# A change to a kernel

A Trainium2 kernel in raw Bass. Each change is traced through the code before it is run; then its result is given, and at the end why.

## The inputs

From the reference program:

~~~python
D_MODEL = 1024
BATCH = 1
SEQ = 512
DEPTH = 1
EPS = 1e-6
NEG_INF = -1e30
FORCE_SCORE = 1e4
N_BRANCH = 3
GMLP_WIDTH = 1024
GMLP_GROUPS = 4
GMLP_GROUP_DIM = GMLP_WIDTH // GMLP_GROUPS
GMLP_CHUNK = 128
NSA_HEADS = 16
NSA_KV_GROUPS = 4
NSA_HEAD_DIM = 64
NSA_HPG = NSA_HEADS // NSA_KV_GROUPS
NSA_Q_WIDTH = NSA_HEADS * NSA_HEAD_DIM
NSA_KV_WIDTH = NSA_KV_GROUPS * NSA_HEAD_DIM
CMP_BLOCK = 32
CMP_STRIDE = 16
CMP_HIDDEN = 256
SEL_BLOCK = 64
SEL_TOP_N = 16
WINDOW = 512
NSA_Q_CHUNK = 64
RNN_WIDTH = 1024
RNN_HEADS = 16
RNN_HEAD_DIM = RNN_WIDTH // RNN_HEADS
CONV_WIDTH = 4
LRU_C = 8.0
D_FF = -(-8 * D_MODEL // (3 * 256)) * 256
IN_SPLITS = (GMLP_WIDTH, GMLP_WIDTH, NSA_Q_WIDTH, 6 * NSA_KV_WIDTH, N_BRANCH * NSA_HEADS, RNN_WIDTH, RNN_WIDTH, N_BRANCH * D_MODEL)
D_IN = sum(IN_SPLITS)
DEPTH_2 = 2
HEAD_DIM = 64
N_HEADS_A = 8
N_HEADS_B = 8
N_KV_HEADS_B = 2
DILATED_BRANCHES = ((128, 1), (512, 4), (2048, 16))
WINDOW_B = 128
REL_BUCKETS = 32
RWKV_HEAD = 64
def setup_inputs(seed=0):
    out = dict(first_inputs(seed))
    for name, value in second_inputs(seed + 1).items():
        if name != "x":
            out[name + "_2"] = value
    return out
def setup_inputs(seed=0):
    import zlib
    import numpy as np
    out = dict(_drawn_inputs(seed))
    spreads = {}
    factors = {'gmlp_ln_b': 2.707,
     'nsa_pe_k': 8.0,
     'rnn_ba': 4.947,
     'rnn_bx': 3.595,
     'attn_sink_2': 8.0,
     'rk_gn_w_2': 2.744,
     'rk_gn_b_2': 6.57,
     'rk_w1_2': 6.127,
     'rk_w2_2': 5.954}
    for name, (base, spread) in spreads.items():
        noise = np.random.default_rng([zlib.crc32(name.encode()), seed]).standard_normal(out[name].shape)
        drawn = base * np.exp(spread * noise) if base else spread * noise
        out[name] = __import__('jax').numpy.asarray(drawn.astype(out[name].dtype))
    for name, factor in factors.items():
        out[name] = (out[name] * factor).astype(out[name].dtype)
    return out
~~~

## The kernel

This version passes the check below. Parts that the changes do not touch are left out, as marked.

~~~python
import math
import numpy as np
import concourse.bass as bass
from concourse import mybir
F32 = mybir.dt.float32
F32R = mybir.dt.float32r
BF16 = mybir.dt.bfloat16
ALU = mybir.AluOpType
ACT = mybir.ActivationFunctionType
AX = mybir.AxisListType
P = 128
S = 512
# ... lines 13 to 29 left out
CH = 64
NCH = S // CH
# ... lines 32 to 78 left out
    def at(self, *event):
        if self.counting:
            return self.values.get(event)
        return self.values[event]
# ... lines 83 to 85 left out
    def wait_ge(self, mark):
        if mark is None or self.signals.counting:
            return
        sem, value = mark
        if self.met.get(sem.name, 0) < value:
            self.met[sem.name] = value
            self.e.wait_ge(sem, value)
    def up(self, name, *events, by=1):
        s = self.signals
        s.counts[name] = s.counts.get(name, 0) + by
        self.newest = (s.semaphore(name), s.counts[name])
        for event in events:
            s.values[event] = self.newest
        return self.newest[0], by
# ... lines 100 to 109 left out
def memory(nc, I, out):
    g = Core()
    g.I, g.out, g.sig = I, out, Signals(nc)
    g.at = g.sig.at
    base = -(-nc.sbuf_base // 64) * 64
    g.psum = [nc.alloc_psum_tensor(f"bank{i}", [P, 512], F32) for i in range(4)]
    g.psum_pair = nc.alloc_psum_tensor("banks4_5", [P, 1024], F32)[:, :]
    g.psum += [g.psum_pair[:, 0:512], g.psum_pair[:, 512:1024]]
    g.psum += [nc.alloc_psum_tensor(f"bank{i}", [P, 512], F32) for i in range(6, 8)]
    g.bank_of, g.bank_last, g.turn, g.rotating = {}, {}, 0, ROT
    def area(name, at, n, dtype=F32):
# ... lines 121 to 154 left out
    g.vec, at = {}, 0
# ... lines 156 to 264 left out
        at = W0 + layer * 2 * NB * S
# ... lines 266 to 270 left out
    R = Core()
    g.R = R
    a = Shelf("rwkv", W0, 3 * NB * S + 4 * S)
    R.kv = a.take(2 * NB * S).rearrange("p (a b s) -> p a b s", a=2, s=S)
    R.rT = a.take3(NB, S)
    R.kT, R.vT = R.kv[:, 0], R.kv[:, 1]
    R.hT = R.vT
    R.lw, R.la = a.take(S), a.take(S)
    R.tg = a.take3(2, S)
    W3 = W0 + a.size
    R.mixes = [pair(f"mix{j}", W3 + 2 * j * NB * S, NB * S) for j in range(2)]
    a = Shelf("rwkv_in", W3 + 4 * NB * S, 48 + 3 * S)
    R.own = a.take(48)
    R.raw = [a.take(S) for _ in range(3)]
    R.small = pair("mix_small", W3 + 4 * NB * S + a.size, 3 * S)
    R.kept = three(x_area, S)
    R.AR = [g.slots[(PIECE0["w_ro"] + (j + 1) % 3) % RING].rearrange("p (d c a t) -> p d c a t", d=2, a=2, t=CH) for j in range(3)]
    R.BR = [x_area[:, 2048 * j:2048 * (j + 1)].rearrange("p (a u t) -> p a u t", a=2, t=CH) for j in range(2)]
    a = Shelf("scan_a", SLOT0, 3 * UNIT)
    R.LK = a.take(2048).rearrange("p (a u t) -> p a u t", a=2, t=CH)
    R.X = a.take3(2 * NCH, CH)
    lows = [area(f"scan_low{j}", SLOT0 + 3 * UNIT + (SPLIT0["w_ro"] + j) % 3 * UNIT, UNIT) for j in range(3)]
    R.Y, R.XT = three(lows[0], CH), [three(q, CH) for q in lows[1:]]
    a = Shelf("scan_head", W3 + 2 * NB * S, 2 * NB * S)
    R.eye, R.centre = a.take(CH), a.take(CH)
    R.rm = a.take(S)
    R.wd = [a.take3(2, P) for _ in range(2)]
    R.halves = a.take(48)
    R.w0h, R.a0h, R.ka2, R.omka = R.halves[:, 0:16], R.halves[:, 16:32], R.halves[:, 32:40], R.halves[:, 40:48]
    R.kkh = a.take(8)
    R.kk = a.take(S)
    R.sg, R.ta, R.kd = (a.take3(2, S) for _ in range(3))
    R.e1 = a.take(1056)
    ed = [R.e1[:, 522 * d:522 * d + 522] for d in range(2)]
    R.e0 = three(R.e1[:, 0:1044], 522)[:, :, 1:521].rearrange("p d (c t) -> p d c t", t=65)[:, :, :, 0:CH]
    R.e1s = [three(ed[0][:, 2:522], 65)[:, :, 0:CH], three(ed[1][:, 0:520], 65)[:, :, 0:CH]]
    R.wcs = [a.take3(2, NCH) for _ in range(3)]
    R.BB, R.KB = (a.take3(2, S) for _ in range(2))
    a = Shelf("scan_b", W3, 2 * NB * S)
    R.LM = [a.take3(2 * NCH, CH) for _ in range(2)]
    R.G1, R.TBK = [a.take3(2 * NCH, CH) for _ in range(2)], [a.take3(4 * NCH, CH) for _ in range(2)]
    R.TB, R.TK = [q[:, 0:2 * NCH] for q in R.TBK], [q[:, 2 * NCH:4 * NCH] for q in R.TBK]
    a = Shelf("scan_c", W3 + 4 * NB * S, END - W3 - 4 * NB * S)
    R.wg = [a.take3(2, P) for _ in range(2)]
    R.lm = a.take(2 * 6 * CH).rearrange("p (d l a) -> p d l a", d=2, l=6)
    R.mM = a.take(4 * CH).rearrange("p (d a t) -> p d a t", d=2, a=2)
    assert 48 <= a.top - 16 * CH and a.top <= 48 + 3 * S
    R.TV = [a.take3(NCH, CH) for _ in range(2)]
    R.U, R.SA, R.Sb, R.Sw = (a.take3(2, CH) for _ in range(4))
    R.oS, R.sq = a.take3(2, S), a.take(S)
    R.ys = pair("rwkv_y", W0, NB * S)
# ... lines 322 to 328 left out
    R.t = outcome("rwkv_out", ("w_ro",), NB, "mlp1", "w_m110", rwkv_out, rwkv_gains, g.M[1].hs)
# ... lines 330 to 334 left out
def bank(g, pe, key, i=None):
# ... lines 336 to 371 left out
def gemm_steps(name, kt, blocks):
    last = GROUP_END[GROUP_OF[name]]
    for nb in blocks:
# ... lines 375 to 381 left out
        yield "block", nb
        yield from late
def token_steps(name, sets):
    last = GROUP_END[GROUP_OF[name]]
    for n in range(sets):
        for k in range(1, NB, 2):
            s = SPLIT0[name] + (n * NB + k) // 2 + 3
            if k == NB - 1:
                for qt in range(QT):
                    yield "block", (n, qt)
# ... lines 392 to 443 left out
def out_steps(name, kt, last):
    for f in range(2 * kt):
# ... lines 446 to 448 left out
        if f == kt - 1 or (f == 2 * kt - 1 and not last):
            for q in range(QT):
                yield "block", (f // kt, q)
# ... lines 452 to 753 left out
    L, I = g.L1, g.I
# ... lines 755 to 846 left out
    L, I = g.L1, g.I
# ... lines 848 to 984 left out
    at = 0
# ... lines 986 to 1000 left out
    for qt, at in score_blocks(i):
# ... lines 1002 to 1004 left out
    for qt, at in score_blocks(i):
# ... lines 1006 to 1014 left out
        for kt, at in weight_blocks(i):
# ... lines 1016 to 1025 left out
    for kt, at in weight_blocks(i):
# ... lines 1027 to 1075 left out
        for qt, at in score_blocks(i):
# ... lines 1077 to 1116 left out
        for qt, at in score_blocks(i):
# ... lines 1118 to 1187 left out
        at = j * NB + nb
# ... lines 1189 to 1320 left out
    L, I = g.L1, g.I
# ... lines 1322 to 1575 left out
        at = half_of(half)
# ... lines 1577 to 1580 left out
    A, I = g.A, g.I
# ... lines 1582 to 1609 left out
    for qt, at in attn_blocks(n, i):
# ... lines 1611 to 1619 left out
        for kt, at in attn_blocks(n, i):
# ... lines 1621 to 1629 left out
    for kt, at in attn_blocks(n, i):
# ... lines 1631 to 1703 left out
        for qt, at in attn_blocks(n, i):
# ... lines 1705 to 1859 left out
    return cols(g.R.mixes[WIDE[c][1]], k) if c in WIDE else cols(g.R.small, k % 3)
def mix_sum(g, c, k):
    return g.R.raw[k % 3] if c in WIDE else g.R.kept[:, k, :]
def pe_side_gemm(g, pe, name, blocks, part, ready, after=None):
# ... lines 1864 to 1893 left out
    R, m = g.R, 8 * c + k
# ... lines 1895 to 1898 left out
        before = (c, k - 3) if k >= 3 else ({2: 0, 3: 2}.get(c), (6, 7, 5)[k])
# ... lines 1900 to 1911 left out
        before = (c, k - 3) if k >= 3 else ({4: 1, 5: 4}.get(c), (6, 7, 5)[k])
# ... lines 1913 to 1916 left out
    R, m = g.R, 8 * c + k
# ... lines 1918 to 1942 left out
    R = g.R
# ... lines 1944 to 1978 left out
    R = g.R
# ... lines 1980 to 2018 left out
    R, I = g.R, g.I
# ... lines 2020 to 2041 left out
def pe_heads(pe, out, left, right, start=True, stop=True, cross=0):
    for h in range(2):
        rows, to = slice(64 * h, 64 * h + 64), slice(64 * (h ^ cross), 64 * (h ^ cross) + 64)
        m = pe.e.matmul(out[to], left[rows], right[rows], start=start, stop=stop, skip_group_check=True)
    return m
# ... lines 2047 to 2050 left out
def pe_quarter(pe, out, left, right, frm, to, start=True, stop=True):
    rows, into = slice(64 * frm, 64 * frm + 64), slice(64 * to, 64 * to + 64)
    return pe.e.matmul(out[into], left[rows], right[rows], start=start, stop=stop, skip_group_check=True)
def block(ps, n):
    return ps[:, n * CH:(n + 1) * CH]
def pe_to_pairs(g, pe, key, left, right):
    banks = [bank(g, pe, key + (h,)) for h in range(2)]
    for u in range(2 * NCH):
        for h in range(2):
            m = pe_quarter(pe, block(banks[h], u // 2), left[:, u, :], right[:, u, :], h, u % 2)
    m.then_inc(*pe.up("pe_inverse", ("filled", key + (0,)), ("filled", key + (1,))))
def pe_to_heads(g, pe, key, left, right, cross=0):
    banks = [bank(g, pe, key + (j,)) for j in range(2)]
    for u in range(2 * NCH):
        for h in range(2):
            n = slot(u // NCH, u % NCH, h)
            m = pe_quarter(pe, block(banks[u % 2], u // 2), left[:, n, :], right(n), u % 2, h ^ cross)
    m.then_inc(*pe.up("pe_inverse", ("filled", key + (0,)), ("filled", key + (1,))))
def pe_last_turned(g, pe, key, left, right):
    banks = [bank(g, pe, key + (d,)) for d in range(2)]
    for u in range(2 * NCH):
        m = pe_heads(pe, block(banks[u // NCH], u % NCH), left[:, u, :], right[:, u, :], cross=1)
    m.then_inc(*pe.up("pe_inverse", ("filled", key + (0,)), ("filled", key + (1,))))
def pe_turned_pairs(g, pe, key, src):
    banks = [bank(g, pe, key + (j,)) for j in range(2)]
    for n in range(NCH):
# ... lines 2077 to 2093 left out
    R = g.R
# ... lines 2095 to 2113 left out
def act_head(g, act, b):
    R = g.R
# ... lines 2116 to 2129 left out
    act.e.activation(R.kk, R.kk, ACT.Exp, scale=-0.5).then_inc(*act.up("act_head", ("kk_inverse", b)))
    yield
    for d in range(2):
        at = slice(8 * d + b, 8 * d + b + 1)
# ... lines 2134 to 2145 left out
    act.e.activation(R.kd, R.ta, ACT.Identity, scale=R.ka2[:, b:b + 1], bias=R.omka[:, b:b + 1]).then_inc(*act.up("act_head", ("kd_factor", b)))
# ... lines 2147 to 2150 left out
    if b >= 3:
        act.wait_ge(g.at("advanced", b - 3))
# ... lines 2153 to 2161 left out
    act.e.activation(R.sg, R.sg, ACT.Exp, scale=DECAY).then_inc(*act.up("act_head", ("e2", b)))
    yield
def dve_head(g, dve, b):
    R = g.R
# ... lines 2166 to 2200 left out
    if b >= 3:
        dve.wait_ge(g.at("advanced", b - 3))
    elif b == 0:
        first_rows_free(g, dve)
    for d in range(2):
        dve.e.scalar_tensor_tensor(R.AR[b % 3][:, d, :, 0, :], chunks(R.kk), -2.0, R.e0[:, d], ALU.mult, ALU.mult).then_inc(
# ... lines 2207 to 2216 left out
def pool_head(g, pool, b):
    R = g.R
    if b >= 3:
        pool.wait_ge(g.at("advanced", b - 3))
    elif b == 0:
        first_rows_free(g, pool)
    for d in range(2):
        pool.wait_ge(g.at("e1", b, d))
        pool.e.tensor_tensor(R.AR[b % 3][:, d, :, 1, :], chunks(R.rT[:, b, :]), R.e1s[d], ALU.mult).then_inc(
            *pool.up("pool_head", ("rho", b)))
        yield
def pe_rows(g, pe, b):
    R = g.R
    for d in range(2):
# ... lines 2231 to 2233 left out
        for src, ps in zip((R.BB, R.KB), banks):
            for n in range(NCH // 2):
# ... lines 2236 to 2240 left out
    for c in range(NCH):
        for h in range(2):
            m = pe_quarter(pe, block(banks[h], c // 2), R.vT[:, b, c * CH:(c + 1) * CH], R.centre, h, c % 2)
# ... lines 2244 to 2251 left out
def act_rows(g, act, b):
    R, o = g.R, b % 2
    if b >= 2:
        act.wait_ge(g.at("advanced", b - 2))
    for d in range(2):
        for e in range(2):
            key = ("tbk", b, d, e)
            drain_copy(g, act, key, (R.TB, R.TK)[e][o][:, 8 * d:8 * d + 8, :], packed(filled(g, act, key)[:, :]), key)
            yield
    for h in range(2):
        key = ("tv", b, h)
        drain_copy(g, act, key, by_two(R.TV[o], h), packed(filled(g, act, key)[:, 0:256]), key)
    yield
def dve_rows(g, dve, b):
    R = g.R
# ... lines 2267 to 2275 left out
def pe_middle(g, pe, b):
    R, o = g.R, b % 2
    AR, XT = R.AR[b % 3], R.XT[o]
    for d in range(2):
# ... lines 2280 to 2283 left out
        for q in range(2):
            banks = [bank(g, pe, ("products", b, d, q, h)) for h in range(2)]
            for e, src in enumerate((R.BB, R.KB)):
                for c in range(4 * q, 4 * q + 4):
                    right = AR[:, d, c].rearrange("p a t -> p (a t)")
                    at = (2 * e + c // 2 % 2) * P
                    for h in range(2):
                        m = pe_quarter(pe, banks[h][:, at:at + P], src[:, d, c * CH:(c + 1) * CH], right, h, c % 2)
            m.then_inc(*pe.up("pe_products", ("filled", ("products", b, d, q, 0)), ("filled", ("products", b, d, q, 1))))
            yield
    for d in range(2):
        ps = bank(g, pe, ("x", b, 0, d))
        pe.wait_ge(g.at("xt", b, 0, d))
        for c in range(NCH):
            m = pe_heads(pe, ps[:, c * CH:(c + 1) * CH], XT[:, 8 * d + c, :], R.eye)
        m.then_inc(*pe.up("pe_inverse", ("filled", ("x", b, 0, d))))
        yield
    for name, left, right in (("y", R.LM[1], R.X), ("x", XT, R.Y)):
        for d in range(2):
# ... lines 2303 to 2308 left out
            for u in range(8 * d, 8 * d + 8):
                m = pe_heads(pe, ps[:, u % 8 * CH:(u % 8 + 1) * CH], left[:, u, :], right[:, u, :])
            m.then_inc(*pe.up("pe_inverse", ("filled", (name, b, 1, d))))
            yield
    for level in range(2, 6):
# ... lines 2314 to 2320 left out
        if level == 3:
# ... lines 2322 to 2324 left out
            pe_to_heads(g, pe, ("g1", b), R.LK[:, 1], lambda n: R.TV[o][:, n % 8, :], cross=1)
# ... lines 2326 to 2329 left out
        if level < 5:
            pe_to_pairs(g, pe, ("x", b, level), XT, R.Y)
        else:
            pe_last_turned(g, pe, ("xt", b, level), R.Y, XT)
        yield
def act_middle(g, act, b):
    R, o = g.R, b % 2
# ... lines 2337 to 2341 left out
            k = key + (j,)
            drain_copy(g, act, k, place(j), packed(filled(g, act, k)[:, :]), k)
            yield
    if b >= 2:
        act.wait_ge(g.at("advanced", b - 2))
    for level in range(2):
        for d in range(2):
            whole("x", R.X, d, level)
            yield
    for level in range(1, 6):
        if 1 < level < 5:
            yield from both(("x", b, level), lambda j: by_two(R.X, j))
        yield from both(("xt", b, level), lambda j: R.XT[o][:, 8 * j:8 * j + 8, :])
        if level == 2:
            yield from both(("g1", b), lambda j: by_two(R.G1[o], j))
def dve_middle(g, dve, b):
    R, o = g.R, b % 2
    for d in range(2):
        for q in range(2):
            if b:
                dve.wait_ge(g.at("masked", b - 1, 5, d))
                for j in range(2):
                    dve.wait_ge(g.at("filled", ("g1", b - 1, j)))
            if b >= 2:
                dve.wait_ge(g.at("advanced", b - 2))
            for h in range(2):
                key = ("products", b, d, q, h)
                u = slice(8 * d + 4 * q + h, 8 * d + 4 * q + 4, 2)
                prod = filled(g, dve, key)[:, :].rearrange("p (e n a t) -> p a e n t", e=2, n=2, a=2)
                for a, dst in ((0, R.LK), (1, R.BR[o])):
                    mask = R.mM[:, d, a, :].unsqueeze(1).unsqueeze(1).broadcast_to((P, 2, 2, CH))
                    dve.e.tensor_tensor(dst[:, :, u, :], prod[:, a], mask, ALU.mult).then_inc(
                        *dve.up("dve_middle", ("masked_products", b, d), ("drained", key)))
                    if a == 0:
                        dve.mark("masked_first", b, d)
                yield
    for d in range(2):
        ps = packed(filled(g, dve, ("y", b, 1, d))[:, :])
        dve.e.tensor_tensor(R.Y[:, 8 * d:8 * d + 8, :], ps, R.eye.unsqueeze(1).broadcast_to((P, NCH, CH)), ALU.add).then_inc(
            *dve.up("dve_middle", ("y", b, 1, d), ("drained", ("y", b, 1, d))))
        yield
    for level in range(2, 6):
        for j in range(2):
            key = ("y", b, level, j)
            dve.e.tensor_tensor(by_two(R.Y, j), packed(filled(g, dve, key)[:, :]), R.eye.unsqueeze(1).broadcast_to((P, NCH, CH)),
                                ALU.add).then_inc(*dve.up("dve_middle", key, ("drained", key)))
            yield
def pool_middle(g, pool, b):
    R, o = g.R, b % 2
    def masked(level, d):
        u = slice(8 * d, 8 * d + 8)
        if level >= 2:
            for j in range(2):
                pool.wait_ge(g.at("filled", ("y", b, level - 2, j)) if level > 2 else g.at("xt", b, 0, d))
        pool.e.tensor_tensor(R.LM[level % 2][:, u, :], R.LK[:, 0, u, :], R.lm[:, d, level, :].unsqueeze(1).broadcast_to((P, NCH, CH)),
                             ALU.mult).then_inc(*pool.up("pool_middle", ("masked", b, level, d)))
    for d in range(2):
        u = slice(8 * d, 8 * d + 8)
        pool.wait_ge(g.at("masked_first", b, d))
        if b:
            for j in range(2):
                pool.wait_ge(g.at("filled", ("y", b - 1, 5, j)))
        masked(0, d)
        yield
        pool.wait_ge(pool.newest)
        if b >= 2:
            pool.wait_ge(g.at("advanced", b - 2))
        pool.e.tensor_tensor(R.XT[o][:, u, :], R.LM[0][:, u, :], R.eye.unsqueeze(1).broadcast_to((P, NCH, CH)), ALU.add).then_inc(
            *pool.up("pool_middle", ("xt", b, 0, d)))
        yield
    for level in range(1, 6):
        for d in range(2):
            masked(level, d)
            yield
def pe_advance(g, pe, b):
    R, o = g.R, b % 2
    AR, BR, XT, G1, TB, TK, TV = R.AR[b % 3], R.BR[o], R.XT[o], R.G1[o], R.TB[o], R.TK[o], R.TV[o]
    before, answer, change = ([g.psum[4 + k][:, j * CH:(j + 1) * CH] for k in range(2)] for j in range(3))
    O = [g.psum[6 + d] for d in range(2)]
    for i in range(NCH):
# ... lines 2422 to 2434 stand in the diff
        if i:
            pe.wait_ge(g.at("u", b, i))
        else:
            for j in range(2):
                pe.wait_ge(g.at("g1", b, j))
                pe.wait_ge(g.at("xt", b, 5, j))
                pe.wait_ge(g.at("tv", b, j))
            for d in range(2):
                pe.wait_ge(g.at("tbk", b, d, 0))
# ... lines 2444 to 2465 stand in the diff
    steps = g.psum_pair.rearrange("p (k x) -> p k x", k=2)
    before, answer, change = (steps[:, :, j * CH:(j + 1) * CH] for j in range(3))
    dve.wait_ge(g.at("wc", b))
    for i in range(NCH):
        if i:
            dve.wait_ge(g.at("filled", ("as", b, i)))
            dve.e.tensor_tensor(R.U, before, R.G1[o][:, i:2 * NCH - i:2 * NCH - 1 - 2 * i, :], ALU.add).then_inc(
                *dve.up("dve_advance", ("u", b, i)))
            if i < NCH - 1:
                dve.wait_ge(g.at("state", b, i - 1))
                w = wc.rearrange("p d c -> p (d c)")[:, i:2 * NCH - i:2 * NCH - 1 - 2 * i].unsqueeze(2).broadcast_to((P, 2, CH))
                dve.e.tensor_tensor(R.Sw, R.Sb, w, ALU.mult).then_inc(*dve.up("dve_advance", ("carried", b, i)))
        yield
        dve.wait_ge(g.at("filled", ("sa", b, i)))
        dve.e.tensor_copy(R.SA, answer).then_inc(*dve.up("dve_advance", ("sa", b, i)))
        yield
        if i < NCH - 1:
            dve.wait_ge(g.at("filled", ("ds", b, i)))
            if i:
                dve.wait_ge(g.at("carried", b, i))
            for d in range(2):
                c = (i, NCH - 1 - i)[d]
                new = change[:, 1 - c % 2, :]
                if i:
                    dve.e.scalar_tensor_tensor(R.Sb[:, d, :], new, wc[:, d, c:c + 1], R.Sw[:, d, :], ALU.mult, ALU.add).then_inc(
                        *dve.up("dve_advance", ("state", b, i)))
                else:
                    dve.e.tensor_scalar(R.Sb[:, d, :], new, wc[:, d, c:c + 1], None, ALU.mult).then_inc(
                        *dve.up("dve_advance", ("state", b, i)))
        yield
def pe_variance(g, pe, b, d, i=None):
    ps = bank(g, pe, ("variance", b, d), i)
    pe.wait_ge(g.at("o_square", b, d))
    pe.e.matmul(ps[:, :], g.bdm, g.R.sq, start=True, stop=True, skip_group_check=True).then_inc(
        *pe.up("pe_tail", ("filled", ("variance", b, d))))
def pe_gate(g, pe, b, d, i=None):
    ps = bank(g, pe, ("o_gate", b, d), i)
    pe.wait_ge(g.at("wg", b))
    pe.e.matmul(ps[:, :], g.R.wg[b % 2][:, d, :], g.R.tg[:, d, :], start=True, stop=True, skip_group_check=True).then_inc(
        *pe.up("pe_tail", ("filled", ("o_gate", b, d))))
def pe_tail(g, pe, b):
    for d in range(2):
        pe_variance(g, pe, b, d)
        yield
    for d in range(2):
        pe_gate(g, pe, b, d)
    pe.mark("wg_read", b)
    yield
def y_part(g, b):
    return ("w_ro", b), g.R.rT[:, b, :], cols(g.R.ys, b)
def act_tail(g, act, b):
    R = g.R
    act.wait_ge(g.at("advanced", b))
    if b:
        act.wait_ge(g.at("o_sum", b - 1))
        high_part(g, act, *y_part(g, b - 1))
    for d in range(2):
        act.e.activation(R.oS[:, d, :], g.psum[6 + d][:, :], ACT.Copy).then_inc(*act.up("act_tail", ("o_copied", b)))
        yield
    for d in range(2):
        act.wait_ge(g.at("o_copied", b))
        if d:
            act.wait_ge(g.at("o_scaled", b, 0))
        elif b:
            act.wait_ge(g.at("o_scaled", b - 1, 1))
        act.e.activation(R.sq, R.oS[:, d, :], ACT.Square).then_inc(*act.up("act_tail", ("o_square", b, d)))
        yield
        act.e.activation(R.sq, filled(g, act, ("variance", b, d))[:, :], ACT.Ln, bias=g.eps[:, 1:2]).then_inc(
            *act.up("act_tail", ("drained", ("variance", b, d))))
        yield
        act.wait_ge(act.newest)
        act.e.activation(R.sq, R.sq, ACT.Exp, scale=-0.5).then_inc(*act.up("act_tail", ("o_root", b, d)))
        yield
def dve_tail(g, dve, b):
    R = g.R
    for d in range(2):
        dve.wait_ge(g.at("o_root", b, d))
        dve.e.tensor_tensor(R.oS[:, d, :], R.oS[:, d, :], R.sq, ALU.mult).then_inc(*dve.up("dve_tail", ("o_scaled", b, d)))
        yield
    dve.wait_ge(g.at("o_scaled", b, 1))
# ... lines 2546 to 2555 left out
    R = g.R
# ... lines 2557 to 2564 left out
def pe_scan(g, pe, first):
    fence(g, pe, "rwkv_in")
    g.rotating = SCAN_ROT
    stages(pe, first_head(lambda b: pe_head(g, pe, b), first), lambda b: pe_rows(g, pe, b), lambda b: pe_middle(g, pe, b),
           lambda b: pe_advance(g, pe, b), lambda b: pe_tail(g, pe, b))
# ... lines 2570 to 2577 left out
    R = g.R
# ... lines 2579 to 2599 left out
    R, b = g.R, NB - 1
# ... lines 2601 to 2615 left out
def act_rwkv_out(g, act):
    units, late = first_ro_units()
    for event in (("filled", ("g1", NB - 1, 1)), ("masked", NB - 1, 5, 0), ("masked", NB - 1, 5, 1),
                  ("advanced", NB - 2)):
# ... lines 2620 to 2633 left out
    R, (_, late) = g.R, first_ro_units()
# ... lines 2635 to 2724 left out
    R = g.R
# ... lines 2726 to 2743 left out
def sp_program(g, sp):
# ... lines 2745 to 2749 left out
    for i, (name, a, n) in enumerate(PIECES):
# ... lines 2751 to 2759 left out
        if 0 <= i - PIECE0["w_ro"] < RING:
            sp.wait_ge(g.at("advanced", NB - RING + i - PIECE0["w_ro"]))
# ... lines 2762 to 2766 left out
def program(nc, I, out):
# ... lines 2768 to 2773 left out
    with nc.Block() as block:
        block.tensor(lambda e: pe_program(g, Lane("pe", e, g.sig)))
        block.scalar(lambda e: act_program(g, Lane("act", e, g.sig)))
        block.vector(lambda e: dve_program(g, Lane("dve", e, g.sig)))
        block.gpsimd(lambda e: pool_program(g, Lane("pool", e, g.sig)))
        block.sync(lambda e: sp_program(g, Lane("sp", e, g.sig)))
# ... lines 2780 to 2880 left out
    I = {n: nc.dram_tensor(f"in_{n}", a.shape, mybir.dt.from_np(a.dtype), kind="ExternalInput").ap()
         for n, a in arrays.items()}
# ... lines 2883 to 2888 left out
~~~

## The check

Each version is built for the chip and then run in the instruction-level simulator with its race detector on. The run must end, and the outputs must be finite and agree with the reference within bounds. A version can fail by a data race, a semaphore race, a deadlock, NaN or inf, wrong values, a read of memory that it has not written, or a refusal by the build. The simulator fills memory that was never written with NaN and refuses most reads of bytes that still belong to an earlier tile.

## Change 1, to the kernel above

~~~diff
--- before.py
+++ after.py
@@ -2422,13 +2422,14 @@
         at = [(d, (i, NCH - 1 - i)[d]) for d in range(2)]
         heads = [(d, c, h, slot(d, c, h)) for d, c in at for h in range(2)]
         if i:
+            pe.wait_ge(g.at("o_added", b, i - 1))
             pe.wait_ge(g.at("state", b, i - 1))
             (d, c), (e, f) = at
             pe_heads(pe, before[d], AR[:, d, c, 0, :], R.Sb[:, d, :], stop=False, cross=1)
             pe_heads(pe, block(O[e], f), R.Sb[:, e, :], AR[:, e, f, 1, :], stop=False)
-            pe_heads(pe, block(O[d], c), R.Sb[:, d, :], AR[:, d, c, 1, :], stop=False)
             pe_heads(pe, before[e], AR[:, e, f, 0, :], R.Sb[:, e, :], stop=False, cross=1).then_inc(
                 *pe.up("pe_advance", ("filled", ("as", b, i))))
+            pe_heads(pe, block(O[d], c), R.Sb[:, d, :], AR[:, d, c, 1, :], stop=False).then_inc(*pe.up("pe_advance", ("o_begun", b, i)))
         elif b:
             pe.wait_ge(g.at("o_copied", b - 1))
         yield
@@ -2444,22 +2445,24 @@
                 pe.wait_ge(g.at("tbk", b, d, 1))
                 pe.wait_ge(g.at("masked_products", b, d))
         for d, c, h, n in heads:
-            pe_quarter(pe, answer[h], XT[:, 8 * d + c, :], R.U[:, d, :] if i else G1[:, 8 * d + c, :], 1 - h, c % 2,
-                       start=i == 0, stop=False)
+            m = pe_quarter(pe, answer[h], XT[:, 8 * d + c, :], R.U[:, d, :] if i else G1[:, 8 * d + c, :], 1 - h, c % 2,
+                           start=i == 0, stop=False)
+        m.then_inc(*pe.up("pe_advance", ("filled", ("sa", b, i))))
+        if i:
+            pe.wait_ge(g.at("o_begun", b, i))
+        for d, c, h, n in heads:
+            pe_quarter(pe, block(O[d], c), TV[:, n % 8, :], BR[:, 1, n, :], c % 2, h, start=i == 0, stop=False)
+        yield
+        pe.wait_ge(g.at("sa", b, i))
         if i < NCH - 1:
             for d, c, h, n in heads:
                 pe_quarter(pe, change[1 - c % 2], TK[:, n, :], TV[:, n % 8, :], c % 2, h, start=False, stop=False)
-        for d, c, h, n in heads:
-            m = pe_quarter(pe, block(O[d], c), TV[:, n % 8, :], BR[:, 1, n, :], c % 2, h, start=i == 0, stop=False)
-        m.then_inc(*pe.up("pe_advance", ("filled", ("sa", b, i))))
-        yield
-        pe.wait_ge(g.at("sa", b, i))
+            for d, c, h, n in heads:
+                m = pe_quarter(pe, change[1 - c % 2], TB[:, n, :], R.SA[:, h, :], c % 2, h, start=False)
+            m.then_inc(*pe.up("pe_advance", ("filled", ("ds", b, i))))
         for d, c, h, n in heads:
             m = pe_quarter(pe, block(O[d], c), R.SA[:, h, :], BR[:, 0, n, :], c % 2, h, start=False)
-        if i < NCH - 1:
-            for d, c, h, n in heads:
-                m = pe_quarter(pe, change[1 - c % 2], TB[:, n, :], R.SA[:, h, :], c % 2, h, start=False)
-        m.then_inc(*pe.up("pe_advance", ("advanced", b), ("o_read", b, i), ("filled", ("ds", b, i))))
+        m.then_inc(*pe.up("pe_advance", ("advanced", b), ("o_added", b, i)))
         yield
 def dve_advance(g, dve, b):
     R, o, wc = g.R, b % 2, g.R.wcs[b % 3]
~~~

### Trace

1. The diff in order.
 - For i>0, PE first waits `("o_added", b, i - 1)`. The `O[d]` state product moves behind `before[e]` and increments `pe_advance` as `("o_begun", b, i)`.
 - `("filled", ("sa", b, i))` moves to the last `answer` product in banks 4 and 5.
 - `TV`×`BR[:, 1]` into O (banks 6, 7) follows that increment, behind an `o_begun` wait.
 - `TK`×`TV` into `change` moves behind the `sa` wait, followed by `TB`×`SA` and the `ds` increment, for i<7.
 - `SA`×`BR[:, 0]` into O comes last and carries `advanced` and `o_added`. The name `o_read` disappears.

2. Values for the first trip, i=0. Here `at` = (0,0),(1,7). `answer[h]` uses bank 4+h, row half 1-h and column half c%2, so the four products fill halves 0 and 1 of each bank once with `start=True`. Each start clears bits only in its own bank and quadrants, so no start erases another group. `TV`×`BR` starts each half of O[0] block 0 and O[1] block 7 once. After the DVE copy, `TK` goes to `change[1]` for c=0 and `change[0]` for c=7. Its bits are clear from the `answer` starts, so it overwrites, and `TB` accumulates. The sum is unchanged.

3. Middle trip, i=3: `at` = (0,3),(1,4). `before[0]` and `before[1]` use the default `start=True`, clearing banks 4 and 5 in both halves. `answer` then overwrites with `start=False`, `TK` overwrites its clear columns, and `TB` adds. In O, the state products start blocks 3 and 4, clearing bank bits but keeping data. `TV`×`BR` and `SA`×`BR` add. Could a start clear an unfinished block? Block 2 of O[0] and block 5 of O[1] received their last addend in trip 2, issued earlier, and the Trainium skill's TensorE page says MATMULs complete in program order. The values hold.

4. Does moving `filled sa` earlier let DVE read banks 4 and 5 while PE writes them? DVE runs `tensor_copy(R.SA, answer)` after that event. Until `pe.wait_ge(g.at("sa", b, i))`, this generator issues only `TV`×`BR` to banks 6 and 7. `TK` into `change`, which shares the answer banks, stands behind the wait. Had `TK` stayed in front of it, a bank conflict would follow; it did not stay. Interleaved stages take banks through `bank(...)` under `SCAN_ROT`, whose definition is left out and unaltered.

5. Does DVE's read of `before` collide? `filled as` is on `before[e]`, after `before[d]`. The only subsequent advance product is `O[d]`, in bank 6. The next write to banks 4 and 5 is `answer`, after `g.at("u", b, i)`. Closed by that wait.

6. Row tiles: the PSUM page says writes from different row tiles into one bank and quadrant collide. The state product in O uses row half h into column half h. `TV`×`BR` uses row half c%2 into h. At c=3, h=0, that is row 0 followed by row 1 in one quadrant set of bank 6. Formerly the `as` increment came after both O products, so `u` separated them. Now `O[d]` follows the `as` increment, and `u` alone does not cover it. The added `pe.wait_ge(g.at("o_begun", b, i))` does: its increment sits on the second half of `O[d]`, the last product of the group, and program-order completion includes `O[e]`.

7. The reverse boundary is trip i-1's `SA`×`BR` (row c%2) against trip i's O state product (row h). `ds` now fires before `SA`×`BR`, so `state` no longer orders it. The new `o_added` wait at the top of trip i covers it. `before` versus old `change` in bank 4: `change` uses row 1, and `before[0]` uses row 0 for half 1. The `state` wait follows DVE's `ds` wait, whose increment follows every `TK` and `TB` product. `before` versus `answer` is separated by `u`. `TK`, `TB` and `answer` in bank 4+k all use row 1-k; `TV`×`BR` and `SA`×`BR` share row c%2. No pair remains open.

8. SBUF reuse. DVE overwrites `R.Sb` after `ds(b,i)`. The last PE readers of `Sb`, including the moved `O[d]`, precede `ds` in the queue and were awaited by `o_begun`. `R.SA` is rewritten after `filled sa(b,i+1)`, but `SA`×`BR` of trip i now follows `ds(b,i)`. It still precedes trip i+1's `answer`, so its completion comes before that event. `R.U` is rewritten after `filled as(b,i+1)`, later than trip i's `answer`. All three close.

9. Last trip, i=7: no `ds` is signalled, and DVE asks for it only under `if i < NCH - 1`. `answer` completes, DVE copies, and `SA`×`BR` carries `advanced`. In `up`, repeated events keep the newest mark, so `("advanced", b)` names this final product. All reads of `XT`, `TB`, `TK`, `TV`, `BR`, and PE's writes to both O banks, come no later than it. The next b waits `o_copied` before its O start. Its `answer` writes come after the `sa` wait and after `state(b,6)`, which covers DVE's last `change` read.

10. Deadlock and semaphore meaning. The PE program order is `as`, `o_begun`, `sa`, `ds`, `o_added`. Each self-wait names an already issued product. DVE follows `as`→`u`, `sa` copy, `ds`→`state`, matching PE. The `pe_advance` marks per b are 3 + 6·5 + 4 = 37 instead of 2 + 7·3 = 23, about 296 over eight b. The Trainium skill does not give a ceiling, and waits use the tracked counts. Only PE increments this name in printed code, in completion order. The generator still yields three times per trip, so its alternation with other stages keeps its length.

11. Names: `o_begun` is defined only for i>0 and awaited only there; `o_added(b,i-1)` exists for every use. Is `o_read` still asked for? No printed wait names it; `act_tail` waits `advanced`. The lines around the final tail are left out, so an unseen reader, which would miss its key in `self.values[event]`, cannot be excluded, nor inferred.

12. Weighing: the riskiest new access is `TV`×`BR` into a bank where `O[d]`'s state product may be in flight from another row half. It closes by `pe.wait_ge(g.at("o_begun", b, i))`, with `o_added` closing the matching trip boundary. The `sa`-first handoff closes by moving `TK` behind the `sa` wait. No printed line yields a fault, so the forecast is a clean run; the remainder is the hidden-name risk.

Verdict before the run: it passes the check (chance of passing: 90 in 100).

### Result

The version passed the check. It also gave the right result on a Trainium2 chip.

## Why change 1 passed

A near version failed with a data race:

~~~text
PsumBankConflict: PSUM bank conflict (core 0): DVE READ(banks4_5) and the earlier PE WRITE(banks4_5) both use PSUM bank 4, partitions 0-31, and nothing orders them: the earlier instruction is PE instruction #9103 and engine DVE is only synchronized with PE instructions through #9100.
Prior Instruction I-10902 :  PE Matmult out=[dt.float32@banks4_5_set+128:[[1024, 64], [1, 64]]] in=[dt.float32@scan_c_113_set+339840:[[5280, 64], [1, 64]], dt.float32@scan_b_112_set+530304:[[8192, 64], [1, 64]]] start_tensor_calc=False stop_tensor_calc=False tile_size=(64, 64) tile_position=(64, 0) 
[cut]
~~~

From that version to this one:

~~~diff
--- before.py
+++ after.py
@@ -2423,4 +2423,5 @@
         heads = [(d, c, h, slot(d, c, h)) for d, c in at for h in range(2)]
         if i:
+            pe.wait_ge(g.at("o_added", b, i - 1))
             pe.wait_ge(g.at("state", b, i - 1))
             (d, c), (e, f) = at
@@ -2429,5 +2430,5 @@
             pe_heads(pe, before[e], AR[:, e, f, 0, :], R.Sb[:, e, :], stop=False, cross=1).then_inc(
                 *pe.up("pe_advance", ("filled", ("as", b, i))))
-            pe_heads(pe, block(O[d], c), R.Sb[:, d, :], AR[:, d, c, 1, :], stop=False)
+            pe_heads(pe, block(O[d], c), R.Sb[:, d, :], AR[:, d, c, 1, :], stop=False).then_inc(*pe.up("pe_advance", ("o_begun", b, i)))
         elif b:
             pe.wait_ge(g.at("o_copied", b - 1))
@@ -2448,7 +2449,6 @@
                            start=i == 0, stop=False)
         m.then_inc(*pe.up("pe_advance", ("filled", ("sa", b, i))))
-        if i < NCH - 1:
-            for d, c, h, n in heads:
-                pe_quarter(pe, change[1 - c % 2], TK[:, n, :], TV[:, n % 8, :], c % 2, h, start=False, stop=False)
+        if i:
+            pe.wait_ge(g.at("o_begun", b, i))
         for d, c, h, n in heads:
             pe_quarter(pe, block(O[d], c), TV[:, n % 8, :], BR[:, 1, n, :], c % 2, h, start=i == 0, stop=False)
@@ -2457,9 +2457,11 @@
         if i < NCH - 1:
             for d, c, h, n in heads:
+                pe_quarter(pe, change[1 - c % 2], TK[:, n, :], TV[:, n % 8, :], c % 2, h, start=False, stop=False)
+            for d, c, h, n in heads:
                 m = pe_quarter(pe, change[1 - c % 2], TB[:, n, :], R.SA[:, h, :], c % 2, h, start=False)
             m.then_inc(*pe.up("pe_advance", ("filled", ("ds", b, i))))
         for d, c, h, n in heads:
             m = pe_quarter(pe, block(O[d], c), R.SA[:, h, :], BR[:, 0, n, :], c % 2, h, start=False)
-        m.then_inc(*pe.up("pe_advance", ("advanced", b)))
+        m.then_inc(*pe.up("pe_advance", ("advanced", b), ("o_added", b, i)))
         yield
 def dve_advance(g, dve, b):
~~~

The delicate place is the DVE copy `dve.e.tensor_copy(R.SA, answer)`. It is released by `("filled", ("sa", b, i))`, now carried by the last `answer` product. `answer` and `change` are different columns of the same banks 4 and 5. In the passing order `pe_advance` issues only `TV`×`BR[:, 1]` into banks 6 and 7 between that increment and `pe.wait_ge(g.at("sa", b, i))`, and `TK` into `change` follows that wait.

The near version issued `TK` between the increment and the wait. Its message fits: the PE write at `banks4_5_set+128` is a `change` column, and its operands lie in `scan_c` and `scan_b`, where `TV` and `TK` live. #9103 is three after #9100, likely the last `answer` product; the third `TK` product goes to bank 4 from row tile 64 when `i` is even. The DVE reader is likely the `SA` copy. The rule, from the PSUM page and the message, is bank and quadrant, not address. Before the change, `TK` stood ahead of the `sa` increment, which protected it.

The early increments also need `o_begun` and `o_added`, because O receives products from different row tiles. Removing either wait alone is not run.

The trace in hindsight. The forecast was right. Step 4 decided it: "Had `TK` stayed in front of it, a bank conflict would follow" is what the near version's run shows. Steps 6 and 7 close the row-tile pairs with the two new waits. Recounted: 3 + 30 + 4 = 37 marks against 23, and 296 over eight `b`. Step 4 partly rested on the left-out `SCAN_ROT`, and step 11 on unprinted readers of `o_read`. The pass settles that no missing key stopped the build; it also settles for this run that the rotating banks raised no conflict.

To carry over. When a PE increment is moved earlier to release a DVE read of PSUM, list every PE product between it and the next wait on that reader, and compare them by bank and quadrant. Then recheck which row-tile switches the later increment used to separate.
